# Transformer forward pass with pooled, latent and sparse attention and routed experts

A Trainium2 kernel in Tile, and a series of changes to it. Each change is traced through the code, then its result is given.

A first block mixes attention with windowed pooling and a dense feed-forward, and each call of `layer` then runs latent and sparse attention followed by sixteen experts, taken in eight pairs on the routed path. Matmul operands are often split into a high and a low part, and partial sums gather in PSUM, where tag `A` has four one-bank slots and tag `H` two two-bank slots. `Experts.pump` streams expert weights by DMA into a ring and into the shared tags `act`, `hl` and `pp`, in the order that `KINDS` gives. `routed_experts` gathers token rows into `xg` for two pairs at a time and runs gate, up and down projections for each pair, and `combine` adds the result to `total`, which `residual` has seeded from `xp`. Tracked data dependences, slot releases and a few pins or `issue_after` blocks order the engines.

## The inputs

The reference program's inputs, by name, type and shape:

~~~text
x: float32 [1, 256, 1024]
norm_mix_g: float32 [1, 1024]
w_in: float32 [1, 1024, 4096]
b_gate: float32 [1, 2048]
q_norm_g: float32 [1, 64]
k_norm_g: float32 [1, 64]
w_pool: float32 [1, 4, 128, 128]
pool_scale: float32 [1, 512]
w_branch_attn: float32 [1, 512, 1024]
w_branch_pool: float32 [1, 512, 1024]
w_out: float32 [1, 1024, 1024]
norm_ffn_g: float32 [1, 1024]
w_up: float32 [1, 1024, 5632]
conv_w: float32 [1, 3, 5632]
conv_b: float32 [1, 5632]
w_down: float32 [1, 2816, 1024]
w_in_2: float32 [2, 1024, 1608]
q_norm_g_2: float32 [2, 384]
w_q_up_2: float32 [2, 384, 768]
kv_norm_g_2: float32 [2, 256]
w_uk_2: float32 [2, 256, 512]
w_uv_2: float32 [2, 256, 512]
w_o_2: float32 [2, 1024, 1024]
ln1_g_2: float32 [2, 1024]
ln1_b_2: float32 [2, 1024]
router_w_2: float32 [1024, 16]
router_bias_2: float32 [16]
w_gate_2: float32 [2, 16, 1024, 512]
w_up_2: float32 [2, 16, 1024, 512]
w_down_2: float32 [2, 16, 512, 1024]
ln2_g_2: float32 [2, 1024]
ln2_b_2: float32 [2, 1024]
~~~

## The kernel

This version passes the check below. Parts that the changes do not touch are left out, as marked.

~~~python
from contextlib import ExitStack
import ml_dtypes
import numpy as np
from contextlib import nullcontext
import concourse.bass as bass
import concourse.tile as tile
from concourse import mybir
from concourse.masks import make_identity
F32 = mybir.dt.float32
F32R = mybir.dt.float32r
BF16 = mybir.dt.bfloat16
I32 = mybir.dt.int32
AF = mybir.ActivationFunctionType
ALU = mybir.AluOpType
AX = mybir.AxisListType
PSUM = bass.MemoryType.PSUM
T = 256
D = 1024
KD = D // 128
DFF = 2816
NF = DFF // 128
WINDOWS = (2, 4, 8, 16)
EPS = 1e-6
NEG = -1e30
ALPHA = 4.0 ** 0.25
RING = 56 * 1024
SPAN = ((0, 128), (128, 256))
def body(tc, a, out, dbg=None, upto=None):
    nc = tc.nc
    te, ve, se, ge, sy = nc.tensor, nc.vector, nc.scalar, nc.gpsimd, nc.sync
    ctx = ExitStack()
    const = ctx.enter_context(tc.tile_pool(name="const", bufs=1))
    wp = ctx.enter_context(tc.tile_pool(name="wp", bufs=1))
    psum = ctx.enter_context(tc.tile_pool(name="psum", bufs=1, space=PSUM))
    ring = wp.ring(RING, name="ring")
    def A(name, shape=(128, 512)):
        return psum.tile(list(shape), F32, tag="A", name=name, bufs=4)
    def H(name, shape=(128, 2, 512)):
        return psum.tile(list(shape), F32, tag="H", name=name, bufs=2)
    def act(name, dt=F32, shape=(128, KD, T)):
        return wp.tile(list(shape), dt, tag="act", name=name, bufs=10)
    def hl8(name, dt=F32R, shape=(128, 2, 1024)):
        return wp.tile(list(shape), dt, tag="hl", name=name, bufs=5)
    def pp8(name, dt=F32, shape=(128, 2, 1024)):
        return wp.tile(list(shape), dt, tag="pp", name=name, bufs=2)
    def t2(name, shape=(128, 384), dt=F32):
        return wp.tile(list(shape), dt, tag="t2", name=name, bufs=4)
    def t1(name, shape=(128, T), dt=F32):
        return wp.tile(list(shape), dt, tag="t1", name=name, bufs=2)
    def pin(i):
        return tc.keep_in_program_order(i)
    def mm(o, l, r, start, stop):
        return te.matmul(o, lhsT=l, rhs=r, start=start, stop=stop, skip_group_check=True)
    def mm3(o, wh, wl, xh, xl, start, stop):
        mm(o, wh, xh, start, False)
        mm(o, wh, xl, False, False)
        return mm(o, wl, xh, False, stop)
    def transposed(o, x, start):
        te.matmul(o, lhsT=x, rhs=ident, is_transpose=True, start=start, stop=False, skip_group_check=True)
    def lo_of(dst, src, hi, eng=None):
        return (eng or ve).tensor_tensor(out=dst, in0=src, in1=hi.bitcast(F32), op=ALU.subtract)
    def split(raw, shape=(1024,), eng=None, tile_=hl8, scale=1.0):
        t = tile_("hl", F32R, (128, 2, 1024))
        n = int(np.prod(shape))
        hi, lo = (t[:, i, 0:n] for i in range(2))
        if len(shape) == 2:
            hi, lo = (v.rearrange("p (a b) -> p a b", b=shape[1]) for v in (hi, lo))
        if raw is not None:
            se.activation(hi, raw, AF.Copy, scale=scale)
            HI["lo"] = lo_of(lo, raw, hi, eng)
        return hi, lo
    HI = {}
    def keep_warm(n, dst):
        for _ in range(n):
            te.transpose(dst, ident, ident)
    behind = const.tile([128, 3], F32, name="behind")
    def after(i, col):
        ve.tensor_scalar(behind[:, i:i + 1], col, 1.0, 1.0, op0=ALU.max, op1=ALU.min)
    def table(func, col):
        se.activation(warm[:, 1:2], col, func, scale=0.0, bias=epsc[0:1, 0:1])
    epsc = const.tile([128, 2], F32, name="epsc")
    ve.memset(epsc[:, 0:1], EPS)
    ve.memset(epsc[:, 1:2], 1e-5 / ALPHA ** 2)
    warm = const.tile([1, 8], F32, name="warm")
    ident = const.tile([128, 128], F32, name="ident")
    make_identity(nc, ident)
    identb = const.tile([128, 128], BF16, name="identb")
    ge.tensor_copy(identb, ident)
    idg = const.tile([128, 192], F32R, name="idg")
    ge.tensor_copy(idg[:, 32:160], ident)
# ... lines 91 to 96 left out
    W = {}
    def load(name, src, shape):
        t = ring.tile(list(shape), F32, name=name)
        sy.dma_start(t, src)
        W[name] = t
    rows = t2("rows", (128, 4, 128))
    VO, n_row = {}, [0, 0, 0, 0]
    def add_rows(key, src, b, r):
        ge.dma_start(rows[n_row[b]:n_row[b] + r, b], src.rearrange("(r c) -> r c", c=128))
        VO[key] = (b, n_row[b])
        n_row[b] += r
# ... lines 108 to 120 left out
    for c in range(4):
        for u in range(4):
            if c == u == 0:
                t = W["in00"] = ring.tile([128, 2, 1024], F32, name="in00")
# ... lines 125 to 142 left out
    vg = const.tile([128, 8], F32, name="vg")
# ... lines 144 to 149 left out
    def pre(seq, i, ahead=2, scale=1.0):
        for name, j in seq[pre.done:i + ahead + 1]:
            HI[name, j] = split(W[name][:, j], scale=scale)
        pre.done = max(pre.done, min(i + ahead + 1, len(seq)))
# ... lines 154 to 181 left out
    vec = const.tile([128, 86], F32, name="vec")
# ... lines 183 to 191 left out
    CV = VO["conv_b"][1], v0[3]
# ... lines 193 to 199 left out
    def cload(name, shape, src, dt=F32, eng=None):
        t = const.tile(list(shape), dt, name=name)
        (eng or ge).dma_start(t, src)
        return t
# ... lines 204 to 223 left out
    rw = const.tile([128, (KD + 1) * 16], F32, name="rw")
# ... lines 225 to 228 left out
    st = const.tile([128, 2, 4], F32, name="st")
    rstd1 = const.tile([128, 2], F32, name="rstd1")
# ... lines 231 to 250 left out
    def tm_evac(c, acc):
        for tt in range(2):
            for h in range(2):
                d = qk[:, tt, h * 512:h * 512 + 512] if c == 0 else (vt, ut)[h][:, tt]
                se.activation(d, acc[tt][h], AF.Copy, scale=rstd1[:, tt:tt + 1])
# ... lines 256 to 272 left out
    QT, KT = qkT[:, 0:4], qkT[:, 4:8]
    att = act("att", F32R)
    att_h, att_l = att[:, 0:4], att[:, 4:8]
    rr = const.tile([128, 2, 16], F32, name="rr")
    sm = const.tile([128, 4, 4, 4], F32, name="sm")
    def qk_norm():
# ... lines 279 to 284 left out
        for tt in range(2):
            z = qk[:, tt].rearrange("p (h d) -> p h d", d=64)
            ve.tensor_tensor(out=z, in0=z, in1=rr[:, tt, :, None].to_broadcast([128, 16, 64]), op=ALU.mult)
            for i in range(2):
                ge.tensor_tensor(out=z[:, 8 * i:8 * i + 8], in0=z[:, 8 * i:8 * i + 8],
                                 in1=qkg[:, i, None, :].to_broadcast([128, 8, 64]), op=ALU.mult)
            tmp = t2("rot", (128, 4, 16, 8))
            x1, x2 = z[:, :, 0:8], z[:, :, 8:16]
            co, si = (cs1[:, tt, i, None, :].to_broadcast([128, 16, 8]) for i in range(2))
            ve.tensor_tensor(out=tmp[:, 0], in0=x1, in1=co, op=ALU.mult)
            ve.tensor_tensor(out=tmp[:, 1], in0=x2, in1=si, op=ALU.mult)
            ve.tensor_tensor(out=tmp[:, 2], in0=x2, in1=co, op=ALU.mult)
            ve.tensor_tensor(out=tmp[:, 3], in0=x1, in1=si, op=ALU.mult)
            ve.tensor_tensor(out=x1, in0=tmp[:, 0], in1=tmp[:, 1], op=ALU.subtract)
            ve.tensor_tensor(out=x2, in0=tmp[:, 2], in1=tmp[:, 3], op=ALU.add)
    def qk_transposes():
        for i, dst in enumerate((QT, KT)):
            pt = H("pt", (128, 4, T))
            for tt in range(2):
                for j in range(4):
                    c0 = i * 512 + j * 128
                    te.transpose(pt[:, j, tt * 128:(tt + 1) * 128], qk[:, tt, c0:c0 + 128], ident)
            se.activation(dst, pt, AF.Copy)
    def pair_of(t):
        return t[:, 0], t[:, 1]
    def softmax_heads(S, n_, scale, nscale, values, hi, lo):
        m = sm[:, n_ % 4].rearrange("p f (h t) -> p f h t", t=2)
        P, PT = (v[:, 0:768].rearrange("p (h c) -> p h c", h=2) for v in pair_of(pp8("P")))
        for tt, (c, n) in enumerate(SPAN):
            most = ve.tensor_reduce(out=m[:, 0, :, tt], in_=S[:, :, c:c + n], axis=AX.X, op=ALU.max)
        if isinstance(scale, float):
            ve.tensor_scalar(m[:, 1], m[:, 0], nscale, None, op0=ALU.mult)
        else:
            ve.tensor_tensor(out=m[:, 1], in0=m[:, 0], in1=nscale[:, None, :].to_broadcast([128, 2, 2]), op=ALU.mult)
        for tt, (c, n) in enumerate(SPAN):
            for i in range(2):
                se.activation(P[:, i, c:c + n], S[:, i, c:c + n], AF.Exp,
                              scale=scale if isinstance(scale, float) else scale[:, tt:tt + 1],
                              bias=m[:, 1, i, tt:tt + 1], accum_out=m[:, 2, i, tt:tt + 1])
        ve.reciprocal(m[:, 3], m[:, 2])
        for tt, (c, n) in enumerate(SPAN):
            done = ve.tensor_tensor(out=P[:, :, c:c + n], in0=P[:, :, c:c + n],
                                    in1=m[:, 3, :, tt:tt + 1].to_broadcast([128, 2, n]), op=ALU.mult)
        for i in range(2):
            for b in range(3):
                te.transpose(S[:, i, 128 * b:128 * b + 128], P[:, i, 128 * b:128 * b + 128], ident)
        for i in range(2):
            if i == 0:
                se.activation(PT[:, i], S[:, i, 0:384], AF.Copy)
            else:
                ve.tensor_copy(PT[:, i], S[:, i, 0:384])
        o = S[:, :, 384:512]
        for i in range(2):
            mm(o[64 * i:64 * i + 64, 0], values(0, i), PT[:, i, 0:128], True, True)
        for i in range(2):
            mm(o[64 * i:64 * i + 64, 1], values(0, i), PT[:, i, 128:256], True, False)
        for i in range(2):
            mm(o[64 * i:64 * i + 64, 1], values(1, i), PT[:, i, 256:384], False, True)
        hi, lo = (v.rearrange("p (t c) -> p t c", t=2) for v in (hi, lo))
        se.activation(hi, o, AF.Copy)
        lo_of(lo, o, hi)
        return done, most
    def causal(S):
        for i in range(2):
            for c in (0, 256):
                mm(S[:, i, c:c + 128], identb, at.maskb[:, c:c + 128], False, True)
    def attn1_scores(j):
        S = H("sc")
        for i in range(2):
            r = slice(64 * i, 64 * i + 64)
            mm(S[:, i, 0:128], QT[r, j, 0:128], KT[r, j, 0:128], True, False)
        for i in range(2):
            r = slice(64 * i, 64 * i + 64)
# ... lines 358 to 361 left out
    def pool_mix():
        pm = act("pm", F32R)
        pmx[0] = pm[:, 0:4], pm[:, 4:8]
        for gg in range(2):
            pp = H("pool")
            for b in range(2):
                g = 2 * gg + b
                o, o2 = pp[:, b, 0:T], pp[:, b, T:2 * T]
                u0, u1 = (ut[:, s, g * 128:(g + 1) * 128] for s in range(2))
                mm(o[:, 0:144], u0, band[:, g, 0:144], True, False)
                mm(o[:, 128:256], u1, band[:, g, 144:272], False, True)
                ps = t2("ps", (128, T))
                se.activation(ps, o, AF.Copy)
                mm(o2, wpool[:, g], ps, True, True)
                h = pmx[0][0][:, g]
                se.activation(h, o2, AF.Copy, scale=V("pool_scale", g))
# ... lines 378 to 401 left out
    def rowbb():
        return at.rowb[:, None, :].to_broadcast([128, 2, T])
    gates = [None, None]
    def gate_evac(c):
        def f(b, ps):
            g = gates[c][:, 2 * b:2 * b + 2]
            ve.tensor_tensor(out=g, in0=ps, in1=rowbb(), op=ALU.mult)
            for i in range(2):
                j = 2 * b + i
                se.activation(gates[c][:, j], gates[c][:, j], AF.Sigmoid, bias=V("b_gate", 8 * c + j))
        return f
    mix = [None, None]
    def pool_evac(b, ps):
        ve.tensor_tensor(out=gates[1][:, 2 * b:2 * b + 2], in0=ps, in1=gates[1][:, 2 * b:2 * b + 2], op=ALU.mult)
# ... lines 416 to 450 left out
    def heads1():
        for j in range(4):
            S = attn1_scores(j)
            softmax_heads(S, j, 0.125, -0.125, lambda s, i: vt[:, s, (2 * j + i) * 64:(2 * j + i) * 64 + 64],
                          att_h[:, j], att_l[:, j])
# ... lines 456 to 466 left out
    UP = {}
    def up_split(i, ss=(0, 1)):
        c, o = divmod(i, 2)
        for s in ss:
            UP[i, s] = split(W[f"up{c}{s}"][:, :, o * 128:o * 128 + 128], (KD, 128))
# ... lines 472 to 477 left out
    def row_of(cols):
        pr = A("prow", (128, T))
        for tt in range(2):
            te.transpose(pr[:, tt * 128:(tt + 1) * 128], cols[:, tt:tt + 1].to_broadcast([128, 128]), ident)
        ve.tensor_copy(at.rowb, pr)
# ... lines 483 to 500 left out
    DN, ACTV = {}, {}
    def down_split(k):
        c, o = divmod(k, 2)
        with tc.issue_after(last[0].ins), tc.issue_after(last[1].ins):
            DN[k] = split(W[f"down{c}"][:, o], tile_=act)
    UB = [None]
# ... lines 507 to 536 left out
    def down(k, js=range(8)):
        wh, wl = DN[k]
        ac = ACTV[k]
        for j in js:
            o = yT[j // 2][:, j % 2]
            s = slice(j * 128, (j + 1) * 128)
            mm(o, wh[:, s], ac[:, 0], k == 0 and j % 2 == 0, False)
            mm(o, wh[:, s], ac[:, 1], False, False)
            mm(o, wl[:, s], ac[:, 0], False, k == NF - 1)
# ... lines 546 to 569 left out
    ovf = const.tile([128, 2], F32, name="ovf")
    flag = const.tile([1, 1], I32, name="flag")
    m8 = const.tile([128, 2, 8], F32, name="m8")
    R = const.tile([128, 11, 32], F32, name="R")
    selb = const.tile([128, 2, 16], BF16, name="selb")
    gcol = const.tile([128, 8], F32, name="gcol")
    rn = const.tile([128, 4, 4], F32, name="rn")
    def layer_loads(l, again=False):
        def cols(n, c0, c1):
            load(f"{n}{l}", a["w_in_2"][l, :, c0:c1].rearrange("(k p) f -> p k f", p=128), (128, KD, c1 - c0))
        t = W[f"wi{l}"] = ring.tile([128, KD, 296], F32, name=f"wi{l}")
# ... lines 581 to 592 left out
    KINDS = "rraaaaaarrrrrpphhhhh" + "a" + "rrrraaaaaarrrpphhhhh" * 4
    class Experts:
        def __init__(self, l):
            self.l, self.n, self.final = l, 0, []
            self.todo = [(p, m, h, e) for p in range(8) for m in range(3) for h in range(2) for e in range(2)]
            self.todo[2:10] = self.todo[4:10] + self.todo[2:4]
        def pump(self, n):
            while self.n < min(n, len(self.todo)):
                p, m, h, e = self.todo[self.n]
                shape = [128, 4, 512] if m < 2 else [128, 2, D]
                kind = KINDS[self.n]
                name = f"e{self.l}{p}{m}{h}{e}"
                if p == m == 0:
                    self.n += 2
                    for b in range(2):
                        for e in range(2):
                            t = ring.tile([128, 2, 512], F32, name=name)
                            c0 = 512 * h + 256 * b
                            sy.dma_start(t, a["w_gate_2"][self.l, e, c0:c0 + 256].rearrange("(k p) f -> p k f", p=128))
                            for k in range(2):
                                W[f"e{self.l}00{h}{e}", 2 * b + k] = t[:, k]
                    continue
                if kind == "r":
                    t = ring.tile(shape, F32, name=name)
                else:
                    t = dict(a=act, h=hl8, p=pp8)[kind](name, F32, shape)
                src = a[("w_gate_2", "w_up_2", "w_down_2")[m]][self.l, 2 * p + e]
                src = src.rearrange("(k p) f -> p k f" if m < 2 else "(p k) f -> p k f", p=128)[:, shape[1] * h:shape[1] * (h + 1)]
                if p < 6:
                    sy.dma_start(t, src)
                elif p == 7 and m == 2:
                    self.final.append((t, src))
                    if len(self.final) == 4:
                        for c in (slice(0, 768), slice(768, D)):
                            for t_, s_ in self.final:
                                sy.dma_start(t_[:, :, c], s_[:, :, c])
                elif e:
                    for i in range(2):
                        s = slice(i * shape[1] // 2, (i + 1) * shape[1] // 2)
                        for t_, s_ in (self.last, (t, src)):
                            sy.dma_start(t_[:, s], s_[:, s])
                self.last = t, src
                for k in range(shape[1]):
                    W[name, k] = t[:, k]
                self.n += 1
# ... lines 638 to 648 left out
    def some_stats(parts, s6=None, i=0):
        if s6 is None:
            s6 = const.tile([128, 3, 6], F32, name="s6", tag="s6", bufs=2)
        for j, part in enumerate(parts):
            pin(ve.bn_stats(s6[:, i + j], part))
        return s6
    def layer_norm_stats(parts, s6=None):
        n = 3 if s6 else len(parts)
        s6 = s6 or some_stats(parts)
        mv = const.tile([128, 5], F32, name="mv", tag="mv", bufs=2)
# ... lines 659 to 662 left out
    def normalise(dst, src, mv, eng):
        if eng is se:
            ve.scalar_tensor_tensor(out=mv[:, 4:5], in0=mv[:, 0:1], scalar=-1.0, in1=mv[:, 3:4], op0=ALU.mult, op1=ALU.mult)
            se.activation(dst, src, AF.Identity, scale=mv[:, 3:4], bias=mv[:, 4:5])
        else:
            ve.tensor_scalar(dst, src, mv[:, 0:1], mv[:, 3:4], op0=ALU.subtract, op1=ALU.mult)
    def layer(l, xT, xh, xl, general=False):
        ex = Experts(l)
        def wcol(c, n):
            for g, c0, c1 in (("wa", 0, 672), ("wb", 672, 1184), ("wd", 1184, 1312), ("wi", 1312, 1608)):
                if c < c1:
                    return W[f"{g}{l}"][:, :, c - c0:c - c0 + n]
        iq2, ik2 = act("iq2", F32R, (128, 2, 2, T)), t2("ik2", (128, 2, T), F32R)
        SQ = act("SQ")
# ... lines 677 to 695 left out
        WS, PS = {}, {}
# ... lines 697 to 703 left out
        def proj(i, ahead=1):
            for q in range(ahead + 1):
                prep(i + q)
            if i not in PS:
                both = (0, 1) if i == 0 else (i,)
                for q in both:
                    PS[q] = A("prj", (128, T))
                for k in range(KD):
                    for q in both:
                        wh, wl = WS[q]
                        PS["last"] = mm3(PS[q], wh[:, k], wl[:, k], xh[:, k], xl[:, k], k == 0, k == KD - 1)
            n, j, _ = tiles[i]
            ps = PS[i]
            if n == "iq":
                se.activation(iq2[:, j, 0], ps, AF.Copy)
                lo_of(iq2[:, j, 1], ps, iq2[:, j, 0])
            elif n == "ikdk":
                for k2, p in ((ik2, ps[0:64]), (dk2, ps[64:128])):
                    for r in (slice(0, 64), slice(64, 128)):
                        se.activation(k2[r, 0], p, AF.Copy)
                        lo_of(k2[r, 1], p, k2[r, 0])
            elif n == "dq":
                se.activation(dq2[:, j, 0], ps, AF.Copy)
                lo_of(dq2[:, j, 1], ps, dq2[:, j, 0])
            elif n in dest:
                se.activation(dest[n](j), ps, AF.Copy)
            else:
                o = j + (3 if n == "kva" else 0)
                g = V(f"qn{l}" if n == "qa" else f"kvn{l}", j)
                se.activation(nh[:, o], ps, AF.Copy, scale=g)
                ve.scalar_tensor_tensor(out=nl[:, o], in0=ps, scalar=g, in1=nh[:, o].bitcast(F32), op0=ALU.mult, op1=ALU.subtract)
                se.activation(SQ[:, o], ps, AF.Square)
                if j == 1:
                    ge.tensor_tensor(out=SQ[:, o], in0=SQ[:, o], in1=SQ[:, o - 1], op=ALU.add)
        score = t2("score")
        def token_rows():
            pt = A("ptm", (128, 2, 128))
            for tt in range(2):
                te.transpose(pt[:, tt], tmx[:, tt * 128:tt * 128 + 128], ident)
            ve.tensor_scalar(at.dvw[:, :, 32:96], pt[:, :, 32:96], 1 / ALPHA, None, op0=ALU.mult)
            ve.tensor_scalar(at.dvw[:, :, 96:104], pt[:, :, 96:104], 8 ** -0.5, None, op0=ALU.mult)
        def score_terms(heads, q, k):
            for tt in range(2):
# ... lines 747 to 750 left out
        IS = {}
        def index_scores(g):
# ... lines 753 to 758 left out
            S = IS[g]
# ... lines 760 to 762 left out
            for b, h in enumerate(hs):
                for tt, (c, n) in enumerate(SPAN):
                    ve.scalar_tensor_tensor(out=score[:, c:c + n], in0=rl[:, b, c:c + n], scalar=at.dvw[:, tt, 96 + h:97 + h],
                                            in1=(score if h else at.maskb)[:, c:c + n], op0=ALU.mult, op1=ALU.add)
        def key_rope():
            r = slice(64, 128)
            pk = A("pkr", (128, 2, T))
            kt = [t1(f"ktmp{i}")[r] for i in range(2)]
            for i in range(2):
                mm(pk[r, i], at.rep[0:32, i], tmx[0:32, :], i == 0, True)
            for i in range(2):
                ve.tensor_tensor(out=kt[i], in0=pk[r, i], in1=at.krot[r, i], op=ALU.mult)
            ve.tensor_tensor(out=kt[0], in0=kt[0], in1=kt[1], op=ALU.add)
            for i in range(2):
                se.activation(kx[r, 4 * i:4 * i + 4], kt[0][:, None, :].to_broadcast([64, 4, T]), AF.Copy)
        selm = t2("selm", (128, 384), BF16)
        def best_keys():
            for r in range(8):
                for tt, (c, n) in enumerate(SPAN):
                    ve.max(out=m8[:, tt], in_=score[:, c:c + n])
                    ve.match_replace(out=score[:, c:c + n], in_to_replace=m8[:, tt], in_values=score[:, c:c + n], imm_value=-3e38)
            ve.tensor_scalar(score, score, -2e38, NEG, op0=ALU.is_gt, op1=ALU.mult)
            ve.tensor_tensor(out=selm, in0=score, in1=at.maskb, op=ALU.add)
        def latent_stats():
            ps = A("ssq", (128, 4))
            for i, (o, n) in enumerate(((0, 3), (3, 2))):
                for tt in range(2):
                    for k in range(1, n):
                        mm(ps[:, 2 * i + tt:2 * i + tt + 1], SQ[:, o + k, tt * 128:(tt + 1) * 128], one, k == 1, k == n - 1)
            se.activation(rn[:, 0, 0:2], ps[:, 0:2], AF.Sqrt, scale=1.0 / 384, bias=epsc[:, 0:1])
            se.activation(rn[:, 0, 2:4], ps[:, 2:4], AF.Sqrt, scale=1.0 / 256, bias=epsc[:, 0:1])
            table(AF.Exp, rn[0:1, 0, 2:3])
            ve.reciprocal(rn[:, 1], rn[:, 0])
            ve.tensor_scalar(rn[:, 2, 0:2], rn[:, 1, 0:2], 96 ** -0.5, None, op0=ALU.mult)
            ve.tensor_scalar(rn[:, 2, 2:4], rn[:, 1, 2:4], 1 / ALPHA, None, op0=ALU.mult)
            ve.tensor_scalar(rn[:, 3], rn[:, 1], -(96 ** -0.5), None, op0=ALU.mult)
        def key_row():
            pr = A("prk", (128, T))
            for tt in range(2):
                te.transpose(pr[:, tt * 128:(tt + 1) * 128], rn[:, 1, 2 + tt:3 + tt].to_broadcast([128, 128]), ident)
            ve.tensor_copy(at.rowb, pr)
        def keys():
            ukh, ukl = split(W[f"uk{l}"].rearrange("p k f -> p (k f)"))
            pk = [A("knp", (128, 2, T)) for _ in range(2)]
            for jj in range(2):
                for i in range(2):
                    for k in range(2):
                        c = k * 512 + (2 * jj + i) * 128
                        mm3(pk[jj][:, i], ukh[:, c:c + 128], ukl[:, c:c + 128], nh[:, 3 + k], nl[:, 3 + k], k == 0, k == 1)
            key_row()
            for jj in range(2):
                for i in range(2):
                    ve.tensor_tensor(out=kx[0:64, 4 * jj + i:4 * jj + 4:2], in0=pk[jj][64 * i:64 * i + 64],
                                     in1=at.rowb[0:64, None, :].to_broadcast([64, 2, T]), op=ALU.mult)
        def values_():
            uvh, uvl = split(W[f"uv{l}"].rearrange("p k f -> p (k f)"))
            for tt in range(2):
                ps = A("vps")
                for k in range(2):
                    c = slice(k * 512, k * 512 + 512)
                    t_ = slice(tt * 128, tt * 128 + 128)
                    mm(ps, nh[:, 3 + k, t_], uvh[:, c], k == 0, False)
                    mm(ps, nh[:, 3 + k, t_], uvl[:, c], False, False)
                    mm(ps, nl[:, 3 + k, t_], uvh[:, c], False, k == 1)
                se.activation(vm[:, tt], ps, AF.Copy, scale=rn[:, 2, 2 + tt:3 + tt])
        def queries(g):
            qu = W[f"qu{l}"].rearrange("p k (h c) -> p k h c", c=96)[:, :, 2 * g:2 * g + 2]
            hi, lo = (v.rearrange("p (k h) c -> p k h c", h=2) for v in split(None, (6, 128)))
            for d, c in ((slice(0, 96), slice(0, 96)), (slice(96, 128), slice(64, 96))):
                se.activation(hi[:, :, :, d], qu[:, :, :, c], AF.Copy)
                lo_of(lo[:, :, :, d], qu[:, :, :, c], hi[:, :, :, d])
            ps = A("qp", (128, 2, T))
            for i in range(2):
                for k in range(3):
                    mm3(ps[:, i], hi[:, k, i], lo[:, k, i], nh[:, k], nl[:, k], k == 0, k == 2)
            ve.tensor_tensor(out=qx[:, 2 * g:2 * g + 2], in0=ps, in1=at.qrot[:, None, :].to_broadcast([128, 2, T]), op=ALU.mult)
        def mla_scores(j):
            S = H("sc")
            for tt, (c, n) in enumerate(SPAN):
                for i in range(2):
                    h = 2 * j + i
                    mm(S[:, i, c:c + n], qx[:, h, tt * 128:tt * 128 + 128], kx[:, h, 0:n], tt == 0, False)
            causal(S)
            return S
        def mla_pair(j, S):
            return softmax_heads(S, j, rn[:, 2], rn[:, 3, 0:2], lambda s, i: vm[:, s, (2 * j + i) * 64:(2 * j + i) * 64 + 64],
                                 oh[:, j], ol[:, j])
        def dsa_pair(j):
            S = H("sc")
            score_terms([(S[:, i], slice(64 * i, 64 * i + 64)) for i in range(2)], dq2[:, j], dk2)
            for i in range(2):
                mm(S[:, i, 0:384], slopeI[:, 2 * j + i], at.dist, False, False)
            for i in range(2):
                mm(S[:, i, 0:384], identb, selm, False, True)
            softmax_heads(S, j, 0.125, -0.125, lambda s, i: at.dvw[:, s, 32:96], oh[:, 4 + j], ol[:, 4 + j])
        for i in range(4):
            proj(i)
        if not l:
            table(AF.Sqrt, tmx[0:1, 0:1])
        for i in range(4, 9):
            proj(i)
            if i < 8:
                index_scores(i - 4)
            if i == 5:
                key_rope()
                ge.dma_start(slopes, a["c_slope"])
        proj(9)
        proj(10, 0)
        latent_stats()
        keys()
        qx = act("qx")
        oh, ol = act("oh", F32R), act("ol", F32R)
        queries(0)
        S = mla_scores(0)
        queries(1)
        values_()
        first, most = mla_pair(0, S)
        queries(2)
        S = mla_scores(1)
        queries(3)
        mla_pair(1, S)
        for j in (2, 3):
            mla_pair(j, mla_scores(j))
        with tc.issue_after(most.ins):
            best_keys()
        for i in range(11, 13):
            proj(i)
        if not general:
            ex.pump(12)
        acc = [[A(f"wo{tt}{c}") for c in range(2)] for tt in range(2)]
        WO = {}
        def wo_prep(k):
            if k < 8 and k not in WO:
                with tc.issue_after(first.ins):
                    WO[k] = split(W[f"wo{l}{k // 2}"][:, k % 2])
        def wo_mm(k, tts):
            wh, wl = WO[k]
            for tt in tts:
                xh_, xl_ = (z[:, k, tt * 128:tt * 128 + 128] for z in (oh, ol))
                for c in range(2):
                    s = slice(c * 512, c * 512 + 512)
# ... lines 904 to 930 left out
        xp = act("xp")
        def affine(dst, src, k, eng):
            g, b = V(f"ln1g{l}", k), V(f"ln1b{l}", k)
            if eng is se:
                se.activation(dst, src, AF.Identity, scale=g, bias=b)
            else:
                ve.tensor_scalar(dst, src, g, b, op0=ALU.mult, op1=ALU.add)
        transpose_rows(lambda k, tt: z[:, tt, k], lambda k, ps: affine(xp[:, k], ps, k, (se, ve)[k // 4]), False)
        se.activation(warm[:, 0:1], xp[0:1, 3, 0:1], AF.Sigmoid)
        if dbg is not None and upto == f"xp{l}":
            sy.dma_start(dbg, xp)
            return None
        def residual(sums, tts=range(2)):
            for tt in tts:
                for k in (7, 3, 6, 2, 5, 1, 4, 0):
                    transposed(sums[tt][:, k // 4, 128 * (k % 4):128 * (k % 4) + 128], xp[:, k, tt * 128:tt * 128 + 128], k % 4 == 3)
# ... lines 947 to 953 left out
        for tt in range(2):
            mm(pl[:, tt], parts[:, tt * 128:tt * 128 + 128], gsum, True, True)
        def rv(i):
            return R[:, i].rearrange("p (t e) -> p t e", t=2)
        aff, bia, sel, gat, sid = rv(0), rv(1), selb, rv(3), rv(4)
        se.activation(aff, pl, AF.Sigmoid)
        for tt in range(2):
            ge.tensor_copy(zh[:, tt], z[:, tt])
            lo_of(zl[:, tt], z[:, tt], zh[:, tt], ge)
        ve.tensor_tensor(out=bia, in0=aff, in1=rbias[:, None, :].to_broadcast([128, 2, 16]), op=ALU.add)
        b4 = R[:, 1].rearrange("p (g e) -> p g e", e=4)
        cmp = t1("cmp", (128, 2, 8, 4, 4))
        def rank4(out, v, n, c):
            d, o = (cmp[:, i, c:c + n] for i in range(2))
            ve.tensor_tensor(out=d, in0=v[:, :, None, :].to_broadcast([128, n, 4, 4]),
                             in1=v[:, :, :, None].to_broadcast([128, n, 4, 4]), op=ALU.subtract)
            ve.tensor_tensor(out=o.rearrange("p g i j -> p g (i j)"), in0=d.rearrange("p g i j -> p g (i j)"),
                             in1=tri[:, None, :].to_broadcast([128, n, 16]), op=ALU.is_gt)
            ve.tensor_reduce(out=out, in_=o, axis=AX.X, op=ALU.add)
        rank, two = (R[:, i].rearrange("p (g e) -> p g e", e=4) for i in (10, 5))
        rank4(rank, b4, 8, 0)
        ve.scalar_tensor_tensor(out=two, in0=rank, scalar=1.5, in1=b4, op0=ALU.is_lt, op1=ALU.mult)
        q8 = [R[:, 9, 8 * i:8 * i + 8] for i in range(3)]
        ve.tensor_reduce(out=q8[0], in_=two, axis=AX.X, op=ALU.add)
        rank4(q8[1].rearrange("p (t g) -> p t g", t=2), q8[0].rearrange("p (t g) -> p t g", t=2), 2, 0)
        ve.tensor_scalar(q8[2], q8[1], 0.5, None, op0=ALU.is_lt)
        ve.scalar_tensor_tensor(out=sel.rearrange("p t (g e) -> p (t g) e", e=4), in0=rank,
                                scalar=1.5, in1=q8[2][:, :, None].to_broadcast([128, 8, 4]), op0=ALU.is_lt, op1=ALU.mult)
        total = [H(f"sum{tt}") for tt in range(2)]
        residual(total)
        pkb = A("rank", (128, 512))
        pk = pkb[:, 0:32].rearrange("p (t e) -> p t e", t=2)
        keep_warm(16, pkb[:, 128:256])
        U, O1 = upb[:, 0], upb[:, 1]
        mm(pk[:, 0], U, sel[:, 0], True, True)
        mm(pk[:, 1], O1, sel[:, 0], True, False)
        mm(pk[:, 1], U, sel[:, 1], False, True)
        keep_warm(6, pkb[:, 128:256])
        ve.scalar_tensor_tensor(out=sid, in0=pk, scalar=1.0, in1=sel, op0=ALU.add, op1=ALU.mult)
        XG, GS, Y, S6 = {}, {}, {}, {}
        def slots(q):
            G = t2("G", (128, 2, 256), F32R)
            for tt in range(2):
                ve.tensor_tensor(out=G[:, tt].rearrange("p (e s) -> p e s", s=64), in0=iota64[:, None, :].to_broadcast([128, 4, 64]),
                                 in1=sid[:, tt, 4 * q:4 * q + 4, None].to_broadcast([128, 4, 64]), op=ALU.is_equal)
            GS[q] = G
        def gather(q, bs=range(4)):
            G = GS[q]
            if q not in XG:
                XG[q] = act("xg", shape=(128, KD, 256))
            xg = XG[q]
            for b in bs:
                pg = A("pg", (128, 2, 256))
                for tt in range(2):
                    for i in range(2):
                        k = 2 * b + i
                        mm(pg[:, i], zh[:, tt, k], G[:, tt], tt == i == 0, False)
                        mm(pg[:, i], zl[:, tt, k], G[:, tt], False, tt == 1)
                for i in range(2):
                    affine(xg[:, 2 * b + i], pg[:, i], 2 * b + i, (se, ve)[i])
        def gate_up(p, m):
            ps = A("gu")
            xg = XG[p // 2]
            for h in range(2):
                if p == m == 0 and h == 1:
                    gather(0, (2, 3))
                for k in range(4):
                    for e in range(2):
                        c = 128 * (p % 2) + 64 * e
                        mm(ps[64 * e:64 * e + 64], xg[:, 4 * h + k, c:c + 64], W[f"e{l}{p}{m}{h}{e}", k],
                           h == 0 and k == 0, h == 1 and k == 3)
            return ps
        GTs = {}
        def slot_rows(p):
            pt = A("pgt", (128, 288))
            g0, g1 = (GS[p // 2][:, tt, 128 * (p % 2):128 * (p % 2) + 128] for tt in range(2))
            mm(pt[:, 160:288], g1, idg[:, 32:160], True, False)
            mm(pt[:, 0:160], g0, idg[:, 0:160], False, False)
            mm(pt[:, 0:32], g1, idg[:, 160:192], False, True)
            for e in range(2):
                r, x = slice(64 * e, 64 * e + 64), 2 * p + e
                ve.tensor_reduce(out=gcol[r, p:p + 1], in_=pt[r, x:x + 17:16], axis=AX.X, op=ALU.add)
            GTs[p] = t1("GT", (128, T), F32R)
            se.activation(GTs[p], pt[:, 32:288], AF.Copy)
        def combine(p, cs=(0, 1), s=slice(0, 512)):
            GT, y = GTs[p], Y[p]
            for c in cs:
                for i in range(2):
                    for tt in range(2):
                        pin(mm(total[tt][:, c, s], GT[:, tt * 128:tt * 128 + 128], y[:, i, c * 512 + s.start:c * 512 + s.stop], False, p == 7 and i == 1))
        def dense_experts():
            sums = act("sums", shape=(128, 2, 2, 512))
            for tt in range(2):
                se.activation(sums[:, tt], total[tt], AF.Copy)
                total[tt] = sums[:, tt]
            for e in range(16):
                wg = []
                for m, n in enumerate(("w_gate_2", "w_up_2", "w_down_2")):
                    src = a[n][l, e].rearrange("(k p) f -> p k f" if m < 2 else "(p k) f -> p k f", p=128)
                    for h in range(2):
                        r = 4 if m < 2 else 2
                        t = ring.tile([128, r, 512 * 4 // r], F32, name="dw")
                        sy.dma_start(t, src[:, r * h:r * h + r])
                        wg.append(t)
                aT = act("daT", shape=(128, 4, 512))
                for j in range(4):
                    ps = A("dgu", (128, 2, T))
                    for m in range(2):
                        for k in range(KD):
                            mm(ps[:, m], wg[2 * m + k // 4][:, k % 4, j:512:4], xp[:, k], k == 0, k == KD - 1)
                    sg = t2("dsg", (128, T))
                    se.activation(sg, ps[:, 0], AF.Silu)
                    ve.tensor_tensor(out=aT[:, j, 0:T], in0=ps[:, 1], in1=sg, op=ALU.mult)
                for tt in range(2):
                    for c in range(2):
                        s = slice(c * 512, c * 512 + 512)
                        ps = A("ddn")
                        for k in range(4):
                            mm(ps, aT[:, k, tt * 128:tt * 128 + 128], wg[4 + k // 2][:, k % 2, s], k == 0, k == 3)
                        d = sums[:, tt, c]
                        ve.scalar_tensor_tensor(out=d, in0=ps, scalar=gat[:, tt, e:e + 1], in1=d, op0=ALU.mult, op1=ALU.add)
        def gates_():
            ve.scalar_tensor_tensor(out=gat, in0=sid, scalar=0.5, in1=aff, op0=ALU.is_gt, op1=ALU.mult)
            ve.tensor_reduce(out=R[:, 7, 2:4], in_=gat, axis=AX.X, op=ALU.add)
            ve.reciprocal(R[:, 7, 4:6], R[:, 7, 2:4])
            ve.scalar_tensor_tensor(out=gat, in0=gat, scalar=1 / ALPHA, in1=R[:, 7, 4:6, None].to_broadcast([128, 2, 16]), op0=ALU.mult, op1=ALU.mult)
        def routed_experts():
            ex.pump(21)
# ... lines 1082 to 1088 left out
            for tt in range(2):
                mm(count, O1, sel[:, tt], tt == 0, tt == 1)
            ve.tensor_reduce(out=ovf[:, l:l + 1], in_=count, axis=AX.X, op=ALU.max)
            if l == 1:
                ve.tensor_tensor(out=flag, in0=ovf[0:1, 0:1], in1=ovf[0:1, 1:2], op=ALU.max)
            for p in range(8):
                ex.pump(12 * p + 22)
                psg = gate_up(p, 0)
                ex.pump(12 * p + 24)
                sg = t2("sg", (128, 512))
                se.activation(sg, psg, AF.Silu)
                if p == 7:
                    table(AF.Sqrt, sg[0:1, 0:1])
                slot_rows(p)
                psu = gate_up(p, 1)
                y = Y[p] = act("y", F32R, (128, 2, D))
                ex.pump(12 * p + 28)
                with (tc.issue_after(GTs["rows"]) if p > 1 else nullcontext()):
                    ve.scalar_tensor_tensor(out=sg, in0=psu, scalar=gcol[:, p:p + 1], in1=sg, op0=ALU.mult, op1=ALU.mult)
                if p:
                    combine(p - 1, (0,))
                if p % 2 == 1 and p < 7:
                    slots(p // 2 + 1)
                pt = A("pact", (128, 4, 128))
                for k in range(4):
                    pin(te.transpose(pt[:, k], sg[:, k:512:4], ident))
                aT = t2("aT", (128, 4, 128))
                se.activation(aT, pt, AF.Copy)
                if p:
                    combine(p - 1, (1,))
                pd = [A("pd") for _ in range(2)]
                def down(h, c, s=slice(0, 512), b=None):
                    for k in range(2):
                        for e in range(2):
                            mm(pd[c if b is None else b][64 * e:64 * e + 64, s], aT[:, 2 * h + k, 64 * e:64 * e + 64],
                               W[f"e{l}{p}2{h}{e}", k][:, c * 512 + s.start:c * 512 + s.stop], h == 0 and k == 0, h == 1 and k == 1)
                def rows_out(c, s=slice(0, 512), b=None):
                    h_, l_ = (y[:, i, c * 512 + s.start:c * 512 + s.stop] for i in range(2))
                    ps = pd[c if b is None else b][:, s]
                    se.activation(h_, ps, AF.Copy)
                    lo = lo_of(l_, ps, h_)
                    GTs["rows"] = lo.ins
                    if b is not None:
                        pin(lo)
                if p == 7:
                    for h in range(2):
                        down(h, 0)
                    rows_out(0)
                    s, t = slice(0, 256), slice(256, 512)
                    for h in range(2):
# ... lines 1139 to 1141 left out
                    for tt in range(2):
                        S6[tt] = some_stats([total[tt][:, 0]])
                    rows_out(1, s)
                    pd.append(A("pd"))
# ... lines 1146 to 1149 left out
                    for tt in range(2):
                        some_stats([total[tt][:, 1, s]], S6[tt], 1)
                    combine(7, (1,), t)
                    for tt in range(2):
                        some_stats([total[tt][:, 1, t]], S6[tt], 2)
                    break
                for h in range(2):
# ... lines 1157 to 1205 left out
    keep = ctx.enter_context(tc.tile_pool(name="keep", bufs=1, space=bass.MemoryType.DRAM)).tile([128, KD, T], F32, name="keep")
# ... lines 1207 to 1274 left out
_CONST = constants()
_INS = [
# ... lines 1277 to 1281 left out
def kernel(**inputs):
# ... lines 1283 to 1286 left out
    for name, v in [(n, inputs[n]) for n in _INS] + list(_CONST.items()):
        v = np.ascontiguousarray(v)
        arrays[f"in_{name}_dram"] = v
        args[name] = nc.dram_tensor(f"in_{name}_dram", v.shape, mybir.dt.from_np(v.dtype), kind="ExternalInput").ap()
    out = nc.dram_tensor("out_0_dram", (1, T, D), F32, kind="ExternalOutput").ap()
# ... lines 1292 to 1296 left out
~~~

## The check

Each version is built for the chip and then run in the instruction-level simulator with its race detector on. The run must end, and the outputs must be finite and agree with the reference within bounds. A version can fail by a data race (a PSUM bank conflict among them), a semaphore race, a deadlock, NaN or inf, wrong values, a read of memory that it has not written, or a refusal by the build. The simulator fills memory that was never written with NaN and refuses most reads of bytes that still belong to an earlier tile. Tile gives a tile its slot at its first write; tiles of one tag take their slots in the order in which the code first writes them, while other ready work may be reordered; a deadlock over slots is found when the kernel is built.

## Change 1, to the kernel above

~~~diff
--- before.py
+++ after.py
@@ -1,7 +1,6 @@
 from contextlib import ExitStack
 import ml_dtypes
 import numpy as np
-from contextlib import nullcontext
 import concourse.bass as bass
 import concourse.tile as tile
 from concourse import mybir
@@ -1011,6 +1010,7 @@
                         mm(pg[:, i], zl[:, tt, k], G[:, tt], False, tt == 1)
                 for i in range(2):
                     affine(xg[:, 2 * b + i], pg[:, i], 2 * b + i, (se, ve)[i])
+        GTs = {}
         def gate_up(p, m):
             ps = A("gu")
             xg = XG[p // 2]
@@ -1101,10 +1101,8 @@
                     table(AF.Sqrt, sg[0:1, 0:1])
                 slot_rows(p)
                 psu = gate_up(p, 1)
-                y = Y[p] = act("y", F32R, (128, 2, D))
                 ex.pump(12 * p + 28)
-                with (tc.issue_after(GTs["rows"]) if p > 1 else nullcontext()):
-                    ve.scalar_tensor_tensor(out=sg, in0=psu, scalar=gcol[:, p:p + 1], in1=sg, op0=ALU.mult, op1=ALU.mult)
+                pin(ve.scalar_tensor_tensor(out=sg, in0=psu, scalar=gcol[:, p:p + 1], in1=sg, op0=ALU.mult, op1=ALU.mult))
                 if p:
                     combine(p - 1, (0,))
                 if p % 2 == 1 and p < 7:
@@ -1122,14 +1120,13 @@
                         for e in range(2):
                             mm(pd[c if b is None else b][64 * e:64 * e + 64, s], aT[:, 2 * h + k, 64 * e:64 * e + 64],
                                W[f"e{l}{p}2{h}{e}", k][:, c * 512 + s.start:c * 512 + s.stop], h == 0 and k == 0, h == 1 and k == 1)
+                y = Y[p] = act("y", F32R, (128, 2, D))
                 def rows_out(c, s=slice(0, 512), b=None):
                     h_, l_ = (y[:, i, c * 512 + s.start:c * 512 + s.stop] for i in range(2))
                     ps = pd[c if b is None else b][:, s]
                     se.activation(h_, ps, AF.Copy)
                     lo = lo_of(l_, ps, h_)
-                    GTs["rows"] = lo.ins
-                    if b is not None:
-                        pin(lo)
+                    pin(lo)
                 if p == 7:
                     for h in range(2):
                         down(h, 0)
~~~

The change pins the gating multiply and every `lo_of` in `rows_out` to program order instead of using `issue_after`, moves the `y` tile call below the combines, and adds an earlier `GTs = {}`. Two things are to be checked: whether the pinned instructions can all issue in program order without waiting on a slot freed later, and whether `y`'s first write still finds an `act` slot behind the pumped weights.

The newly pinned instructions are vector ones. The multiply writes `sg`, which `se.activation(sg, psg, AF.Silu)` has already placed, and reads `psu` and `gcol`. `lo_of(l_, ps, h_)` fills the second half of `y`, placed by `se.activation(h_, ps, AF.Copy)`. Neither is a first write, and each input comes from a line above. In the code pair p's multiply stands below the `lo_of` of pair p-1, which needs only that pair's `pd` and `h_`. The pinned `pact` transposes read `sg`, and `combine` reads `Y[p - 1]`; both are made above them. No pinned instruction reads a value written below it.

The `act("y", ...)` call grants nothing. The first write stays in `rows_out`, below `ex.pump(12 * p + 28)`, and the combines that the call crosses use `Y[p - 1]`. In pair 0 that pump reaches `KINDS[25:28]`, three `a` tiles. `gate_up(0, 1)` releases four, the up weights of `KINDS[2:6]`: three slots go to the pumped weights, and `y` takes its slot in the same order of first writes as before the move. Both `GTs = {}` lines run before `routed_experts` stores anything.

Verdict: it passes the check.

Result: the version passed the check.

## Change 2, on top of change 1

~~~diff
--- before.py
+++ after.py
@@ -802,16 +802,16 @@
             ve.tensor_copy(at.rowb, pr)
         def keys():
             ukh, ukl = split(W[f"uk{l}"].rearrange("p k f -> p (k f)"))
-            pk = [A("knp", (128, 2, T)) for _ in range(2)]
             for jj in range(2):
+                ps = A("knp", (128, 2, T))
                 for i in range(2):
                     for k in range(2):
                         c = k * 512 + (2 * jj + i) * 128
-                        mm3(pk[jj][:, i], ukh[:, c:c + 128], ukl[:, c:c + 128], nh[:, 3 + k], nl[:, 3 + k], k == 0, k == 1)
-            key_row()
-            for jj in range(2):
+                        mm3(ps[:, i], ukh[:, c:c + 128], ukl[:, c:c + 128], nh[:, 3 + k], nl[:, 3 + k], k == 0, k == 1)
+                if jj == 0:
+                    key_row()
                 for i in range(2):
-                    ve.tensor_tensor(out=kx[0:64, 4 * jj + i:4 * jj + 4:2], in0=pk[jj][64 * i:64 * i + 64],
+                    ve.tensor_tensor(out=kx[0:64, 4 * jj + i:4 * jj + 4:2], in0=ps[64 * i:64 * i + 64],
                                      in1=at.rowb[0:64, None, :].to_broadcast([64, 2, T]), op=ALU.mult)
         def values_():
             uvh, uvl = split(W[f"uv{l}"].rearrange("p k f -> p (k f)"))
@@ -1010,7 +1010,6 @@
                         mm(pg[:, i], zl[:, tt, k], G[:, tt], False, tt == 1)
                 for i in range(2):
                     affine(xg[:, 2 * b + i], pg[:, i], 2 * b + i, (se, ve)[i])
-        GTs = {}
         def gate_up(p, m):
             ps = A("gu")
             xg = XG[p // 2]
~~~

The change makes `keys` take one `knp` tile per `jj`, calls `key_row` after the first tile's matmuls, and removes one of the two `GTs = {}` lines. Two things are to be checked: whether `knp`, `prk` and the second `knp` get `A` slots in that order with `at.rowb` written before the multiplies read it, and whether `GTs` is bound before every function that uses it runs.

One `knp` tile is 2 KiB a partition, one bank, and `A` has four such slots. The first is filled by 12 matmuls. `key_row()` then places `prk` with two transposes of `rn[:, 1, ...]`, computed in `latent_stats`, and `ve.tensor_copy(at.rowb, pr)` is its only reader. Two multiplies read the first `knp`, and the second `knp` follows. Three tiles want three slots at most, and no release they need stands below them. The copy into `at.rowb` stands above all four multiplies, a tracked read after write. Within a tile the `i == 1` group starts after the six matmuls of `i == 0`; its start flag clears written-bits and not data, as the Trainium skill's page "PSUM — Partial Sum Buffer" states, so both halves stay readable.

The `GTs = {}` that remains stands between `gate_up` and `slot_rows`. `gate_up` does not name `GTs`. `slot_rows` and `combine` look it up when `routed_experts`, defined below, calls them, and it is bound by then.

Verdict: it passes the check.

Result: the version passed the check.

## Change 3, on top of change 2

~~~diff
--- before.py
+++ after.py
@@ -310,7 +310,7 @@
         m = sm[:, n_ % 4].rearrange("p f (h t) -> p f h t", t=2)
         P, PT = (v[:, 0:768].rearrange("p (h c) -> p h c", h=2) for v in pair_of(pp8("P")))
         for tt, (c, n) in enumerate(SPAN):
-            most = ve.tensor_reduce(out=m[:, 0, :, tt], in_=S[:, :, c:c + n], axis=AX.X, op=ALU.max)
+            ve.tensor_reduce(out=m[:, 0, :, tt], in_=S[:, :, c:c + n], axis=AX.X, op=ALU.max)
         if isinstance(scale, float):
             ve.tensor_scalar(m[:, 1], m[:, 0], nscale, None, op0=ALU.mult)
         else:
@@ -342,7 +342,7 @@
         hi, lo = (v.rearrange("p (t c) -> p t c", t=2) for v in (hi, lo))
         se.activation(hi, o, AF.Copy)
         lo_of(lo, o, hi)
-        return done, most
+        return done
     def causal(S):
         for i in range(2):
             for c in (0, 256):
@@ -768,12 +768,10 @@
             pk = A("pkr", (128, 2, T))
             kt = [t1(f"ktmp{i}")[r] for i in range(2)]
             for i in range(2):
-                mm(pk[r, i], at.rep[0:32, i], tmx[0:32, :], i == 0, True)
-            for i in range(2):
+                mm(pk[r, i], at.rep[0:32, i], tmx[0:32, :], True, True)
                 ve.tensor_tensor(out=kt[i], in0=pk[r, i], in1=at.krot[r, i], op=ALU.mult)
-            ve.tensor_tensor(out=kt[0], in0=kt[0], in1=kt[1], op=ALU.add)
-            for i in range(2):
-                se.activation(kx[r, 4 * i:4 * i + 4], kt[0][:, None, :].to_broadcast([64, 4, T]), AF.Copy)
+            ge.tensor_tensor(out=kx[r], in0=kt[0][:, None, :].to_broadcast([64, 8, T]),
+                             in1=kt[1][:, None, :].to_broadcast([64, 8, T]), op=ALU.add)
         selm = t2("selm", (128, 384), BF16)
         def best_keys():
             for r in range(8):
@@ -835,15 +833,13 @@
                 for k in range(3):
                     mm3(ps[:, i], hi[:, k, i], lo[:, k, i], nh[:, k], nl[:, k], k == 0, k == 2)
             ve.tensor_tensor(out=qx[:, 2 * g:2 * g + 2], in0=ps, in1=at.qrot[:, None, :].to_broadcast([128, 2, T]), op=ALU.mult)
-        def mla_scores(j):
+        def mla_pair(j):
             S = H("sc")
             for tt, (c, n) in enumerate(SPAN):
                 for i in range(2):
                     h = 2 * j + i
                     mm(S[:, i, c:c + n], qx[:, h, tt * 128:tt * 128 + 128], kx[:, h, 0:n], tt == 0, False)
             causal(S)
-            return S
-        def mla_pair(j, S):
             return softmax_heads(S, j, rn[:, 2], rn[:, 3, 0:2], lambda s, i: vm[:, s, (2 * j + i) * 64:(2 * j + i) * 64 + 64],
                                  oh[:, j], ol[:, j])
         def dsa_pair(j):
@@ -870,20 +866,14 @@
         latent_stats()
         keys()
         qx = act("qx")
-        oh, ol = act("oh", F32R), act("ol", F32R)
         queries(0)
-        S = mla_scores(0)
         queries(1)
         values_()
-        first, most = mla_pair(0, S)
         queries(2)
-        S = mla_scores(1)
         queries(3)
-        mla_pair(1, S)
-        for j in (2, 3):
-            mla_pair(j, mla_scores(j))
-        with tc.issue_after(most.ins):
-            best_keys()
+        oh, ol = act("oh", F32R), act("ol", F32R)
+        first = [mla_pair(j) for j in range(4)][0]
+        best_keys()
         for i in range(11, 13):
             proj(i)
         if not general:
@@ -978,16 +968,13 @@
         ve.tensor_scalar(q8[2], q8[1], 0.5, None, op0=ALU.is_lt)
         ve.scalar_tensor_tensor(out=sel.rearrange("p t (g e) -> p (t g) e", e=4), in0=rank,
                                 scalar=1.5, in1=q8[2][:, :, None].to_broadcast([128, 8, 4]), op0=ALU.is_lt, op1=ALU.mult)
-        total = [H(f"sum{tt}") for tt in range(2)]
-        residual(total)
-        pkb = A("rank", (128, 512))
-        pk = pkb[:, 0:32].rearrange("p (t e) -> p t e", t=2)
-        keep_warm(16, pkb[:, 128:256])
+        pk = A("rank", (128, 2, 16))
         U, O1 = upb[:, 0], upb[:, 1]
         mm(pk[:, 0], U, sel[:, 0], True, True)
         mm(pk[:, 1], O1, sel[:, 0], True, False)
         mm(pk[:, 1], U, sel[:, 1], False, True)
-        keep_warm(6, pkb[:, 128:256])
+        total = [H(f"sum{tt}") for tt in range(2)]
+        residual(total, range(2 if general else 1))
         ve.scalar_tensor_tensor(out=sid, in0=pk, scalar=1.0, in1=sel, op0=ALU.add, op1=ALU.mult)
         XG, GS, Y, S6 = {}, {}, {}, {}
         def slots(q):
@@ -1039,7 +1026,7 @@
             for c in cs:
                 for i in range(2):
                     for tt in range(2):
-                        pin(mm(total[tt][:, c, s], GT[:, tt * 128:tt * 128 + 128], y[:, i, c * 512 + s.start:c * 512 + s.stop], False, p == 7 and i == 1))
+                        mm(total[tt][:, c, s], GT[:, tt * 128:tt * 128 + 128], y[:, i, c * 512 + s.start:c * 512 + s.stop], False, p == 7 and i == 1)
         def dense_experts():
             sums = act("sums", shape=(128, 2, 2, 512))
             for tt in range(2):
@@ -1101,14 +1088,14 @@
                 slot_rows(p)
                 psu = gate_up(p, 1)
                 ex.pump(12 * p + 28)
-                pin(ve.scalar_tensor_tensor(out=sg, in0=psu, scalar=gcol[:, p:p + 1], in1=sg, op0=ALU.mult, op1=ALU.mult))
+                ve.scalar_tensor_tensor(out=sg, in0=psu, scalar=gcol[:, p:p + 1], in1=sg, op0=ALU.mult, op1=ALU.mult)
                 if p:
                     combine(p - 1, (0,))
                 if p % 2 == 1 and p < 7:
                     slots(p // 2 + 1)
                 pt = A("pact", (128, 4, 128))
                 for k in range(4):
-                    pin(te.transpose(pt[:, k], sg[:, k:512:4], ident))
+                    te.transpose(pt[:, k], sg[:, k:512:4], ident)
                 aT = t2("aT", (128, 4, 128))
                 se.activation(aT, pt, AF.Copy)
                 if p:
@@ -1125,7 +1112,8 @@
                     ps = pd[c if b is None else b][:, s]
                     se.activation(h_, ps, AF.Copy)
                     lo = lo_of(l_, ps, h_)
-                    pin(lo)
+                    if b is not None:
+                        pin(lo)
                 if p == 7:
                     for h in range(2):
                         down(h, 0)
~~~

The change merges `mla_scores` into `mla_pair`, reworks `key_rope`, drops `keep_warm` calls, several pins and `best_keys`' `issue_after`, and gives `residual` a range dependent on `general`. Two things are to be checked: whether `key_rope`'s two `start=True` matmuls leave both halves of `pk` intact for their readers, and whether `total[0]` and `total[1]` both receive `residual` on the routed path before `combine` accumulates into them.

`pk` in `key_rope` is one 2 KiB bank. The first matmul fills `pk[r, 0]`, the multiply into `kt[0]` reads it, and only then does the second matmul write the bank, because accesses to one bank are kept in program order. Its start flag meets a half that has already been read, and `ge` adds `kt[0]` and `kt[1]` from SBUF.

On the routed path `range(2 if general else 1)` is `range(1)`. The loop over `tts` in `residual` runs for `tt = 0` alone, where the version it starts from covered both tiles, so `total[1]` loses its eight transposes. Its first write becomes the matmul in `combine(0, (0,))` in pair 1, with start False. That takes a slot of `H` whose banks earlier tiles, the `sc` scores among them, wrote by matmul, and no start flag clears them for the new tile. Where a written-bit is set, a matmul without the flag adds to what lies there, says the Trainium skill's page "PSUM — Partial Sum Buffer". The accumulation reads an earlier tile's bytes through `total[1]`.

Verdict: it reads memory that it has not written, or goes out of bounds.

Result: the version read memory that it had not written, or went out of bounds.

~~~text
RuntimeError: Attempt to read data for psum tensor sum1_5237 (id: 108) accessed memory that's potentially conflicting with
  - pt_5167 (line 38, 
~~~
